# A change to a kernel

A Trainium2 kernel in raw Bass. Each change is traced through the code before it is run; then its result is given, and at the end why.

## The inputs

From the reference program:

~~~python
D_MODEL = 1024
BATCH = 1
SEQ = 1024
DEPTH = 1
MIX_WIDTH = D_MODEL
ATT_WIDTH = MIX_WIDTH // 2
RNN_WIDTH = MIX_WIDTH - ATT_WIDTH
N_ATT_HEADS = 4
ATT_HEAD_DIM = ATT_WIDTH // N_ATT_HEADS
QK_DIM = ATT_HEAD_DIM // 2
N_RNN_BLOCKS = 8
RNN_BLOCK = RNN_WIDTH // N_RNN_BLOCKS
CONV_WIDTH = 4
LRU_C = 8.0
N_GROUPS = 4
EXPERTS_PER_GROUP = 8
N_EXPERTS = N_GROUPS * EXPERTS_PER_GROUP
TOP_K = 2
EXPERT_FF = D_MODEL // 2
Q_BLOCK = 128
MOE_CHUNK = 128
NORM_EPS = 1e-6
HEAD_NORM_EPS = 1e-5
IN_COLS = 3 * ATT_WIDTH + 2 * RNN_WIDTH
kernel_name = 'hymba_diffattn_rglru_hiermoe'
_drawn_inputs = setup_inputs
def setup_inputs(seed: int = 0) -> dict:
    key = jax.random.key(seed)
    ks = jax.random.split(key, 24)
    f32 = jnp.float32
    nrm = lambda k, shape, scale: jax.random.normal(k, shape, f32) * scale
    u = jax.random.uniform(ks[12], (DEPTH, RNN_WIDTH), f32, 0.9, 0.999)
    sa = u ** (1.0 / LRU_C)
    return {
        'x': jax.random.normal(ks[0], (BATCH, SEQ, D_MODEL), f32),
        'mix_norm_w': 1.0 + nrm(ks[1], (DEPTH, D_MODEL), 0.02),
        'w_in': nrm(ks[2], (DEPTH, D_MODEL, IN_COLS), D_MODEL ** -0.5),
        'lambda_q1': nrm(ks[3], (DEPTH, QK_DIM), 0.1),
        'lambda_k1': nrm(ks[4], (DEPTH, QK_DIM), 0.1),
        'lambda_q2': nrm(ks[5], (DEPTH, QK_DIM), 0.1),
        'lambda_k2': nrm(ks[6], (DEPTH, QK_DIM), 0.1),
        'head_norm_w': 1.0 + nrm(ks[7], (DEPTH, ATT_HEAD_DIM), 0.02),
        'conv_w': nrm(ks[8], (DEPTH, CONV_WIDTH, RNN_WIDTH), CONV_WIDTH ** -0.5),
        'conv_b': nrm(ks[9], (DEPTH, RNN_WIDTH), 0.01),
        'w_rgate': nrm(ks[10], (DEPTH, N_RNN_BLOCKS, RNN_BLOCK, RNN_BLOCK), RNN_BLOCK ** -0.5),
        'b_rgate': nrm(ks[11], (DEPTH, RNN_WIDTH), 0.01),
        'w_igate': nrm(ks[13], (DEPTH, N_RNN_BLOCKS, RNN_BLOCK, RNN_BLOCK), RNN_BLOCK ** -0.5),
        'b_igate': nrm(ks[14], (DEPTH, RNN_WIDTH), 0.01),
        'lru_lambda': jnp.log(sa) - jnp.log1p(-sa),
        'w_out': nrm(ks[15], (DEPTH, MIX_WIDTH, D_MODEL), MIX_WIDTH ** -0.5),
        'ffn_norm_w': 1.0 + nrm(ks[16], (DEPTH, D_MODEL), 0.02),
        'w_router_group': nrm(ks[17], (DEPTH, D_MODEL, N_GROUPS), D_MODEL ** -0.5),
        'b_router_group': nrm(ks[18], (DEPTH, N_GROUPS), 0.01),
        'w_router_expert': nrm(ks[19], (DEPTH, D_MODEL, N_EXPERTS), D_MODEL ** -0.5),
        'b_router_expert': nrm(ks[20], (DEPTH, N_EXPERTS), 0.01),
        'w_exp_gate': nrm(ks[21], (DEPTH, N_EXPERTS, D_MODEL, EXPERT_FF), D_MODEL ** -0.5),
        'w_exp_up': nrm(ks[22], (DEPTH, N_EXPERTS, D_MODEL, EXPERT_FF), D_MODEL ** -0.5),
        'w_exp_down': nrm(ks[23], (DEPTH, N_EXPERTS, EXPERT_FF, D_MODEL), EXPERT_FF ** -0.5),
        'final_norm_w': 1.0 + nrm(jax.random.fold_in(key, 99), (D_MODEL,), 0.02),
    }
def setup_inputs(seed=0):
    import zlib
    import numpy as np
    out = dict(_drawn_inputs(seed))
    spreads = {}
    factors = {'lambda_q2': 35.024,
     'b_rgate': 35.199,
     'b_igate': 33.283,
     'b_router_group': 3.235,
     'b_router_expert': 4.45,
     'final_norm_w': 8.156}
    for name, (base, spread) in spreads.items():
        noise = np.random.default_rng([zlib.crc32(name.encode()), seed]).standard_normal(out[name].shape)
        drawn = base * np.exp(spread * noise) if base else spread * noise
        out[name] = __import__('jax').numpy.asarray(drawn.astype(out[name].dtype))
    for name, factor in factors.items():
        out[name] = (out[name] * factor).astype(out[name].dtype)
    return out
~~~

## The kernel

This version passes the check below. Parts that the changes do not touch are left out, as marked.

~~~python
from contextlib import ExitStack
import concourse.bass as bass
from concourse import mybir
P = 128
F32 = mybir.dt.float32
F32R = mybir.dt.float32r
I32 = mybir.dt.int32
U32 = mybir.dt.uint32
ALU = mybir.AluOpType
ACT = mybir.ActivationFunctionType
AX = mybir.AxisListType
SEQ = 1024
D = 1024
KT = D // P
TT = SEQ // P
HALF = 512
HEADS = 4
DH = 128
QK = 64
CT = 4
# ... lines 21 to 23 left out
NG = 4
# ... lines 25 to 28 left out
NX = SEQ * 2 // P - 1
# ... lines 30 to 34 left out
        self.eng, self.own = eng, own
# ... lines 36 to 41 left out
        self.sem, self.count = sem, 0
def span(start, n):
    return slice(start, start + n) if isinstance(start, int) else bass.ds(start, n)
def split_products(pe, out, lh, ll, rh, rl, start, stop):
    nc_mm = pe.matmul
    for o, h in zip(out, range(len(out))):
        nc_mm(o, lh, rh[h], start=start, stop=False)
    for o, h in zip(out, range(len(out))):
        nc_mm(o, lh, rl[h], start=False, stop=False)
    for o, h in zip(out, range(len(out))):
        last = nc_mm(o, ll, rh[h], start=False, stop=stop)
    return last
# ... lines 54 to 56 left out
    at = (f % 2) * HALF + (f // 2 + 1) * P
    return slice(at, at + P)
ROW_WIDTH = [(TT - s) * P for s in range(TT)]
def score_products(pe, ps_s, q_of, k_of, s):
    qt = slice((TT - 1 - s) * P, (TT - s) * P)
    for lo in range(0, ROW_WIDTH[s], HALF):
        cols = slice(lo, min(lo + HALF, ROW_WIDTH[s]))
        for n, (q_part, k_part) in enumerate(((0, 0), (0, 1), (1, 0))):
            for c in range(2):
                rows = slice(QK * c, QK * c + QK)
                mm = pe.matmul(ps_s[c][:, cols], q_of(q_part, rows, qt), k_of(k_part, rows, cols),
                               start=n == 0, stop=n == 2)
    return mm
def project_and_recur(nc, io, persist):
    mixT, qkvT, ident = persist["mixT"], persist["qkvT"], persist["ident"]
    with ExitStack() as ctx:
        sb = lambda name, shape, dt=F32: ctx.enter_context(nc.sbuf_tensor(name, shape, dt))
        sem = lambda name: ctx.enter_context(nc.semaphore(name))
# ... lines 75 to 79 left out
        q_parts, k_parts = persist["q_parts"], persist["k_parts"]
# ... lines 81 to 88 left out
        prob, ahead_raw, ahead_first = (persist[n] for n in ("prob", "ahead_raw", "ahead_first"))
# ... lines 90 to 93 left out
        rows = sb("rows", [32, P])
# ... lines 95 to 98 left out
        ps = [ctx.enter_context(nc.psum_tensor(f"ps_proj{n}", [P, 2, HALF], F32)) for n in range(2)]
        ps_t = [ctx.enter_context(nc.psum_tensor(f"ps_turn{n}", [P, 2, HALF], F32)) for n in range(2)]
# ... lines 101 to 287 left out
        def _(dve):
# ... lines 289 to 298 left out
            def low(i, c):
                dve.wait_ge(hi_out, i * 2 + (c + 1))
                at = span(i * 2 * P + c * P, P)
# ... lines 302 to 312 left out
            def convolve(t):
# ... lines 314 to 317 left out
                for back in (1, 2, 3):
                    at = t + 4 * (3 - back)
# ... lines 320 to 402 left out
            dve.tensor_tensor(ahead_first[1], ahead_raw, ahead_first[0].bitcast(F32), ALU.subtract).then_inc(low_here, 1)
        @block.tensor
        def _(pe):
# ... lines 406 to 415 left out
            def part(n, c, h, ks):
# ... lines 417 to 429 left out
            pe.transpose(ps_t[0][:, 0, 0:32], rows[:, :], ident[0:32, 0:32]).then_inc(chan_t, 1)
# ... lines 431 to 449 left out
            for c in range(2):
                part(c + 1, c, 1, range(KT)).then_inc(proj_done, 1)
# ... lines 452 to 455 left out
            for j in range(TT):
                out = ps[j % 2][:, (j // 2) % 2]
                pe.wait_ge(proj_out, 11 if j == 0 else max(12, 9 + j))
                for k in range(KT):
# ... lines 460 to 463 left out
                    mm = pe.matmul(out, hT_lo[:, k, tokens], wv_hi[:, :, k], start=False, stop=k == KT - 1)
                mm.then_inc(proj_done, 1)
                if FIRST_AT <= j < FIRST_AT + EARLY:
                    pe.wait_ge(first_split, 2)
                    pe.wait_ge(gates_read, CT + 1)
                    need(pe, first_read, 2 * (j - FIRST_AT))
                    score_products(pe, [bank[:, :, :].rearrange("p a n -> p (a n)") for bank in ps_t],
                                   lambda part, rows, cols: q_parts[rows, 0, part, cols],
                                   lambda part, rows, cols: k_parts[rows, 0, part, cols], j - FIRST_AT).then_inc(first_scores, 1)
AHEAD = 4 * (HEADS - 1)
def attend(nc, io, persist):
    mixT, qkvT, ident, head_ss = (persist[n] for n in ("mixT", "qkvT", "ident", "head_ss"))
    with ExitStack() as ctx:
        sb = lambda name, shape, dt=F32: ctx.enter_context(nc.sbuf_tensor(name, shape, dt))
        sem = lambda name: ctx.enter_context(nc.semaphore(name))
        q_parts, k_parts = persist["q_parts"], persist["k_parts"]
        v_nat = persist["v_nat"]
        hT_hi, hT_lo = persist["hT"]
        prob, ahead_raw, ahead_first = (persist[n] for n in ("prob", "ahead_raw", "ahead_first"))
        raw_here, high_here, low_here = (persist[n] for n in ("raw_here", "high_here", "low_here"))
        attT = qkvT[:, 6]
        ahead_w = nc.alloc_sbuf_tensor_at("ahead_w", [P, 2, 2, KT, P], F32R, offset=persist["raw_at"])
# ... lines 486 to 494 stand in the diff
        bias_ready = persist["bias_ready"]
        ahead_done = sem("ahead_done")
# ... lines 497 to 499 left out
        scores_read = sem("scores_read")
# ... lines 501 to 511 left out
        width = [(TT - s) * P for s in range(TT)]
# ... lines 513 to 519 left out
        def behind(h, s, k):
            head, e = (h, s - k) if s >= k else (h - 1, s - k + TT)
# ... lines 522 to 524 left out
        def part_of(parts, buffer, part, rows=slice(0, P), cols=slice(0, SEQ)):
            return parts[rows, span(buffer, 1), part, cols].rearrange("p o n -> p (o n)")
        def ahead_weight(f):
            return ahead_first if f == 0 else [ahead_w[:, f % 2, side] for side in range(2)]
        def ahead_home(g, part):
            parts = (q_parts, k_parts)[g // 2 % 2]
            return parts[:, (g // 4 + 1) % 2, part, g % 2 * HALF:(g % 2 + 1) * HALF]
# ... lines 532 to 537 stand in the diff
            for f in range(2, AHEAD // 2):
                sp.wait_ge(low_here, f)
# ... lines 540 to 546 stand in the diff
            for h in range(1, HEADS):
                pool.wait_ge(bias_ready, h)
                if h > 1:
# ... lines 550 to 555 stand in the diff
                step = h * TT + s
                if at := behind(h, s, 3):
                    n, head, e = at
                    act.wait_ge(pv_done, n + 1)
                    act.activation(mixT[:, head + 4, tile_of[e] * P:tile_of[e] * P + P], ps_o[:, 0:DH], ACT.Copy,
                                   scale=inv_sum[:, e, 0:1]).then_inc(out_scaled, 1)
                if at := behind(h, s, 2):
                    n, head, e = at
                    act.wait_ge(turned, n + 1)
                    need(act, pv_done, n)
                    act.activation(attT[:, 0:width[e]], ps_t[:, 0:width[e]], ACT.Copy).then_inc(turned_out, 1)
                if at := behind(h, s, 0):
                    n, head, e = at
                    for c in range(2):
                        act.wait_ge(scores_read, 2 * n + c + 3)
# ... lines 571 to 574 left out
                if (g := LAST_AT.get(step)) is not None:
                    act.wait_ge(ahead_done, g + 1)
                    need(act, scores_done, g // 4 * TT)
                    act.activation(ahead_home(g, 0), ps_a[:, :], ACT.Copy).then_inc(ahead_high, 1)
                if f := SPLIT_AT.get(step):
# ... lines 580 to 585 stand in the diff
                    need(act, out_squared, n - 1)
                    act.activation(junk[:, n % 2], mixT[:, head + 4, tile_of[e] * P:tile_of[e] * P + P], ACT.Square,
                                   accum_out=head_ss[:, span(head * TT + tile_of[e], 1)]).then_inc(out_squared, 1)
# ... lines 589 to 591 left out
        def _(dve):
            link = Link(dve, dve_own)
            dve.sem_inc(scores_read, 2 + 2 * EARLY)
            dve.sem_inc(att_ready, EARLY)
            def emit(h, s):
                step = h * TT + s
                if (g := LAST_AT.get(step - 1)) is not None:
                    dve.wait_ge(ahead_high, g + 1)
                    dve.tensor_tensor(ahead_home(g, 1), ps_a[:, :], ahead_home(g, 0).bitcast(F32),
                                      ALU.subtract).then_inc(ahead_out, 1)
                if at := behind(h, s, 0):
                    n, head, e = at
                    if s == 0:
                        dve.wait_ge(bias_ready, h + 1)
# ... lines 606 to 612 stand in the diff
                    dve.wait_ge(exp_done, n + 1)
                    link(dve.reciprocal(inv_sum[:, e, :], row_sum[:, e, :]))
                    link(dve.scalar_tensor_tensor(out=coef[:, e:e + 1], in0=row_sum[:, e, 0:1], scalar=lam[:, 5:6],
                                                  in1=inv_sum[:, e, 1:2], op0=ALU.mult, op1=ALU.mult))
                    dve.scalar_tensor_tensor(out=prob[:, n % 3, 0, 0:width[e]], in0=prob[:, n % 3, 1, 0:width[e]],
                                             scalar=coef[:, e:e + 1], in1=prob[:, n % 3, 0, 0:width[e]],
                                             op0=ALU.mult, op1=ALU.add).then_inc(att_ready, 1)
                if f := SPLIT_AT.get(step):
                    dve.wait_ge(high_here, f + 1)
                    dve.tensor_tensor(ahead_weight(f)[1], ahead_raw, ahead_weight(f)[0].bitcast(F32),
                                      ALU.subtract).then_inc(low_here, 1)
            pipeline(emit)
        @block.tensor
        def _(pe):
            pe.sem_inc(scores_done, EARLY)
            chunks = [(g, k) for g in range(AHEAD) for k in range(KT)]
            def scores(h, s):
                if s == 0:
# ... lines 631 to 637 stand in the diff
                high, low = ahead_weight(g // 2)
                if k == 0:
                    pe.wait_ge(low_here, g // 2 + 1)
                    need(pe, ahead_out, g)
                tokens = slice(g % 2 * HALF, (g % 2 + 1) * HALF)
                mm = split_products(pe, [ps_a[:, :]], high[:, k], low[:, k], [hT_hi[:, k, tokens]], [hT_lo[:, k, tokens]],
                                    k == 0, k == KT - 1)
                if k == KT - 1:
                    mm.then_inc(ahead_done, 1)
            def emit(h, s):
                if behind(h, s, 0):
                    scores(h, s)
                if at := behind(h, s, 3):
                    n, head, e = at
                    pe.wait_ge(turned_out, n + 1)
                    need(pe, out_scaled, n)
                    for k in range(TT - e):
                        mm = pe.matmul(ps_o[:, 0:DH], attT[:, k * P:(k + 1) * P],
                                       v_nat[:, k, head * DH:(head + 1) * DH],
                                       start=k == 0, stop=k == TT - e - 1)
                    mm.then_inc(pv_done, 1)
                if at := behind(h, s, 2):
                    n, head, e = at
                    pe.wait_ge(att_ready, n + 1)
                    need(pe, turned_out, n)
# ... lines 663 to 668 stand in the diff
def need(eng, sem, value):
    if not isinstance(value, int) or value > 0:
        eng.wait_ge(sem, value)
TILES = range(TT)
KB = 1024
def by_expert(cols):
# ... lines 675 to 677 left out
def mix_and_route(nc, io, persist, ctx):
    mixT, ident, head_ss, head_w = (persist[n] for n in ("mixT", "ident", "head_ss", "head_w"))
    entries, gates, extra, m = (persist[n] for n in ("entries", "gates", "extra", "main_sems"))
    hn_d, x2_d, qkvT = (persist[n] for n in ("hn_d", "x2_d", "qkvT"))
    sb = lambda name, shape, dt=F32: ctx.enter_context(nc.sbuf_tensor(name, shape, dt))
    sem = lambda name: ctx.enter_context(nc.semaphore(name))
# ... lines 684 to 728 left out
    persist["entry5"], persist["y_entry5"] = sb("entry5", [P, 2], I32), sb("y_entry5", [P, 2], I32)
    at = persist["moe_at"] = (nc.sbuf_base + 63) // 128 * 128 + 64
# ... lines 731 to 744 stand in the diff
    over = here("over", [P, NE, TT - 1], 113)
    before_wide = here("before_wide", [P, 2 * TT, NE], 100)
    before = here("before", [P, NX, NE], 102)
    persist["x5_sb"] = here("x5_sb", [P, 2, D], 104)
    ps_y = persist["ps"][0:2]
    ps_h = persist["ps"][2]
    ps_c, ps_r = (persist["ps"][3][:, a] for a in range(2))
    AT_LOGITS, AT_POS, AT_ENTRY = 0, 64, 128
    small_in = sem("small_in")
    x_in = [sem(f"x3_in{n}") for n in range(2)]
    x2_out = [sem(f"x2_out{n}") for n in range(2)]
    hn_out = [sem(f"hn_out{n}") for n in range(2)]
# ... lines 757 to 768 stand in the diff
    hn_ready = sem("hn_ready")
    x2_turned = sem("x2_turned")
# ... lines 771 to 790 left out
    k_order = [4, 5, 6, 7, 0, 1, 2, 3]
    def sync(sp):
# ... lines 793 to 805 left out
        for n in TILES:
            if n + 2 < TT:
                load_x(n + 2)
            if n == TT - 1:
                sp.wait_ge(c_split, 2 * TT)
                for half in range(2):
                    load_gate_up(sp, io, persist, m, expert_of(1), 1, half)
            sp.wait_ge(x2_ready, n + 1)
            sp.dma_start(x2_d[n * P:(n + 1) * P, :], x2_sb[:, n % 2]).then_inc(x2_out[n % 2], 16)
# ... lines 815 to 825 left out
    def gpsimd(pool):
# ... lines 827 to 834 left out
        pool.iota(entry[:, :, :], [[SEQ, 2], [P, TT]], base=1, channel_multiplier=1, **f).then_inc(set_up, 1)
# ... lines 836 to 842 left out
    def scalar(act):
        link = Link(act, act_own)
        def c_rnn(n):
            need(act, y_done, n - 1)
            act.activation(c_hi[:, n % 2, 4:8], mixT[:, 0:4, n * P:(n + 1) * P], ACT.Copy).then_inc(c_high, 1)
        def c_heads(n):
            act.wait_ge(c_turned, n + 1)
# ... lines 850 to 856 stand in the diff
            link(act.activation(hn_sb[:, n % 2], x2_sb[:, n % 2], ACT.Square, accum_out=stat[:, 0, n:n + 1]))
            act.activation(stat[:, 1, n:n + 1], stat[:, 0, n:n + 1], ACT.Sqrt, bias=eps[:, 1:2],
                           scale=1.0 / D).then_inc(root_ready, 1)
        def turned(n):
            act.wait_ge(x2_turned, n + 1)
# ... lines 862 to 880 stand in the diff
        turned(TT - 1)
    def gate_parts(act):
# ... lines 883 to 886 left out
    def vector(dve):
        link = Link(dve, dve_own)
        dve.wait_ge(persist["wout_in"], 32)
        link(dve.tensor_scalar(head_w[:, :], head_w[:, :], 1.0 - LAM_INIT, None, ALU.mult))
        def heads(n):
            need(dve, c_turned, n - 1)
            for h in range(HEADS):
                ins = dve.scalar_tensor_tensor(out=heads_n[:, n % 2, h * DH:(h + 1) * DH],
                                               in0=mixT[:, 4 + h, n * P:(n + 1) * P],
                                               scalar=head_r[:, h * TT + n:h * TT + n + 1], in1=head_w[:, :],
                                               op0=ALU.mult, op1=ALU.mult)
            ins.then_inc(heads_ready, 1)
        def rest_rnn(n):
            dve.wait_ge(c_high, n * 2 + 1)
# ... lines 901 to 914 stand in the diff
            dve.wait_ge(x_in[n % 2], n // 2 * 16 + 16)
            need(dve, x2_out[n % 2], n // 2 * 16)
            need(dve, x2_turned, n - 1)
            dve.tensor_tensor(x2_sb[:, n % 2], ps_y[n % 2][:, :, :].rearrange("p a n -> p (a n)"), x_sb[:, n % 2],
                              ALU.add).then_inc(x2_ready, 1)
# ... lines 920 to 963 left out
        def enter(n):
# ... lines 965 to 967 left out
                dve.sem_inc(entered, 1)
                return
# ... lines 970 to 985 stand in the diff
            dve.tensor_scalar(by_chunk(w_rt[:, k, NG:]), by_expert(w_rt_in[:, k, NG:]), norm_t[:, k:k + 1], None,
                              ALU.mult)
# ... lines 988 to 990 left out
        dve.wait_ge(set_up, 13)
        for n in range(TT + 1):
# ... lines 993 to 1000 stand in the diff
                if n > 1:
                    locate(n - 2)
                    enter(n - 2)
                if n + 1 < TT:
                    rest_rnn(n + 1)
                    rest_heads(n + 1)
# ... lines 1007 to 1037 left out
        dve.tensor_tensor(gates[:, 1, :], gates[:, 1, :], diff[:, 0, :], ALU.subtract).then_inc(gates_ready, 1)
# ... lines 1039 to 1076 left out
                                      op0=ALU.mult, op1=ALU.add))
        dve.tensor_copy(extra[:, 0:NX], slot_f[:, 0, 0:NX]).then_inc(extras_listed, 1)
    def tensor(pe):
# ... lines 1080 to 1096 stand in the diff
        def turn_x2(n):
            pe.wait_ge(x2_ready, n + 1)
            need(pe, x2T_ready, n)
            for k in range(KT):
                mm = pe.transpose(ps_h[:, k // 4, (k % 4) * P:(k % 4 + 1) * P], x2_sb[:, n % 2, k * P:(k + 1) * P], ident[:, :])
            mm.then_inc(x2_turned, 1)
        def router(n):
# ... lines 1104 to 1108 left out
            for k in range(KT):
                mm = pe.matmul(ps_r[:, AT_LOGITS:AT_LOGITS + NG + NE], x2T[:, n % 2, k], w_rt[:, k], start=k == 0, stop=k == KT - 1)
            mm.then_inc(routed, 1)
# ... lines 1112 to 1116 left out
            pe.matmul(ps_r[:, AT_POS:AT_POS + NE], earlier[:, :], both[:, :], start=False, stop=True).then_inc(counted, 1)
        def gather_entries(n):
            for w in range(2):
# ... lines 1120 to 1143 stand in the diff
        def idle_products(times):
            for _ in range(times):
                pe.matmul(ps_y[1][:, 1, 0:P], ident[:, :], ident[:, :], start=True, stop=True)
# ... lines 1147 to 1157 left out
    def overflow_products(pe):
        pe.wait_ge(placed, 2 * TT + 1)
        for n in range(2 * TT):
            mm = pe.matmul(ps_r[:, AT_ENTRY:AT_ENTRY + NX], at_extra[:, n], in_extra[:, n], start=n == 0, stop=n == 2 * TT - 1)
        mm.then_inc(found_sums, 1)
# ... lines 1163 to 1169 left out
    if isinstance(s, int) and s in (0, NE):
# ... lines 1171 to 1205 left out
def experts(nc, io, persist, ctx):
# ... lines 1207 to 1210 left out
    at = persist["moe_at"]
    here = lambda name, shape, kb, dt=F32: nc.alloc_sbuf_tensor_at(name, shape, dt, offset=at + kb * KB)
    sem = lambda name: ctx.enter_context(nc.semaphore(name))
# ... lines 1214 to 1238 left out
    def high(act, q, n, r, u, par):
        if n is not None:
            need(act, q.units_done, n - (RING - 1))
        act.activation(two(w_hi, r), raw_unit(u, par), ACT.Copy).then_inc(q.split_high, 1)
# ... lines 1243 to 1266 left out
    def turn_x(pe, q, par):
        for k in range(KT):
            mm = pe.transpose(ps_t[:, k // 4, (k % 4) * P:(k % 4 + 1) * P], x_sb[:, par, k * P:(k + 1) * P], ident[:, :])
        mm.then_inc(q.x_turned, 1)
    def turn_first(pe):
        for k in range(KT):
            mm = pe.transpose(ps_t[:, k // 4, (k % 4) * P:(k % 4 + 1) * P], x_sb[:, 0, k * P:(k + 1) * P], ident[:, :])
# ... lines 1274 to 1302 left out
    def turn_h(pe, q, n):
        pe.wait_ge(q.h_ready, n + 1)
        for f in range(FT):
            mm = pe.transpose(ps_t[:, 0, f * P:(f + 1) * P], h_sb[:, f * P:(f + 1) * P], ident[:, :])
# ... lines 1307 to 1321 left out
    AHEAD = 4
# ... lines 1323 to 1340 left out
    def load_steps(sp, emit):
        at = lambda s: expert_of(s) if s < NE else None
# ... lines 1343 to 1350 left out
        return (u if isinstance(s, int) and s in (0, NE) else u - FT) % RING
    def more_chunks(eng, body, after=None, ahead=None):
# ... lines 1353 to 1363 left out
    def sync(sp):
        def emit(s, half, par, down_of, gate_up_of):
            if has(s, -2):
                for part in range(2):
                    sp.wait_ge(m.split_low, unit_number(s, (part + 1) * KT // 2))
# ... lines 1369 to 1390 left out
    def gpsimd(pool):
        def step(n, par):
# ... lines 1393 to 1397 left out
        pool.indirect_dma_start(out=x_sb[:, 0], out_offset=None, in_=hn_rows,
                                in_offset=bass.IndirectOffsetOnAxis(ap=entries[:, 0:1], axis=0),
                                bounds_check=2 * SEQ - 1, oob_is_err=False).then_inc(m.x_in[0], 16)
# ... lines 1401 to 1408 left out
        for n in range(NE - 4, NE):
            pool.wait_ge(m.y_ready, n + 1)
            pool.indirect_dma_start(out=y_d, in_=y_sb[:, n % 2], in_offset=None,
                                    out_offset=bass.IndirectOffsetOnAxis(ap=entries[:, n:n + 1], axis=0),
                                    bounds_check=2 * SEQ - 1, oob_is_err=False).then_inc(m.y_out[n % 2], 16)
# ... lines 1414 to 1419 left out
    def scalar(act):
# ... lines 1421 to 1424 left out
        def emit(s, half, par):
            for u in range(UNITS):
                if u == x_unit(s) and has(s):
# ... lines 1428 to 1439 stand in the diff
                ending = isinstance(s, int) and s == NE
                if u == KT + 2 and ending:
# ... lines 1442 to 1461 left out
        def chunk(j):
            x_high(act, x, j, 0)
            for part in range(2):
                act.wait_ge(x.gu_in[0][part], j * 32 + 32)
# ... lines 1466 to 1572 left out
def combine(nc, io, persist, out, ctx):
    gates, stat, eps, at = (persist[n] for n in ("gates", "stat", "norm_eps", "moe_at"))
    x2_sb = x2_all(persist)
# ... lines 1576 to 1578 left out
    sem = lambda name: ctx.enter_context(nc.semaphore(name))
# ... lines 1580 to 1591 left out
    ident, ps = persist["ident"], persist["ps"]
# ... lines 1593 to 1615 left out
    def load_again(sp):
        sp.dma_start(x2_sb, persist["x2_d"].rearrange("(t p) n -> p t n", p=P)).then_inc(again_in, 16)
# ... lines 1618 to 1648 left out
    def sums(pe):
# ... lines 1650 to 1655 left out
        def weighed(t):
            pe.wait_ge(y_in[t], 32)
            for h in range(2):
                mm = pe.matmul(bank_of[t][:, h], gate_at[:, t // 2], y_second[:, t, h * HALF:(h + 1) * HALF],
                               start=False, stop=True)
            mm.then_inc(sums_done, 1)
# ... lines 1662 to 1686 left out
    def squares(act):
        link = Link(act, act_own)
        link(act.activation(stat[:, 1, 0:1], eps, ACT.Sqrt))
        for t in TILES:
            act.wait_ge(sums_done if t in bank_of else sum_ready, t // 2 + 1)
            link(act.activation(y_second[:, t], summed(t), ACT.Square, accum_out=stat[:, 0, t:t + 1]))
            act.activation(stat[:, 1, t:t + 1], stat[:, 0, t:t + 1], ACT.Sqrt, bias=eps,
                           scale=1.0 / D).then_inc(root_ready, 1)
    return dict(load_x2=load_x2, let_go=let_go, load_first=load_first, load_second=load_second, load_again=load_again, store=store, await_again=await_again, sums=sums,
                add_first=add_first, add_again=add_again, finish=finish, squares=squares)
def build(nc, io, out):
    with ExitStack() as ctx:
        persist = {
            "ident": ctx.enter_context(nc.sbuf_tensor("ident", [P, P], F32)),
        }
        persist["head_ss"] = ctx.enter_context(nc.sbuf_tensor("head_ss", [P, HEADS * TT], F32))
        persist["head_w"] = ctx.enter_context(nc.sbuf_tensor("head_w", [P, DH], F32))
        persist["gates"] = ctx.enter_context(nc.sbuf_tensor("gates", [P, 2, TT], F32))
# ... lines 1705 to 1708 left out
        persist["lam_loaded"] = ctx.enter_context(nc.semaphore("lam_loaded"))
        persist["bias_ready"] = ctx.enter_context(nc.semaphore("bias_ready"))
        persist["extra"] = ctx.enter_context(nc.sbuf_tensor("extra", [P, NX + 1], I32))
        persist["x2_d"] = nc.dram_tensor("x2_d", (SEQ, D), F32).ap()
        persist["hn_d"] = nc.dram_tensor("hn_d", (2, SEQ, D), F32).ap()
        persist["y_d"] = nc.dram_tensor("y_d", (2 * SEQ, D), F32).ap()
# ... lines 1715 to 1721 stand in the diff
        persist["v_nat"] = qkvT[:, 8:12].rearrange("p t n -> p (t n)").rearrange("p (k n) -> p k n", n=HALF)
        persist["prob"] = nc.alloc_sbuf_tensor_at("prob", [P, 3, 2, SEQ], F32, offset=nc.sbuf_base - 12 * SEQ * 4)
        persist["ahead_raw"] = qkvT[:, 7].rearrange("p (k n) -> p k n", n=P)
        for name in ("raw_here", "high_here", "low_here"):
            persist[name] = ctx.enter_context(nc.semaphore(name))
        mix_at = persist["mix_at"] = nc.sbuf_base
        persist["wout_at"] = mix_at + 76672
        with nc.sbuf_tensor("mixT", [P, 2 * CT, SEQ], F32) as mixT:
            persist["mixT"] = mixT
            parts_at = persist["parts_at"] = nc.sbuf_base
            with nc.sbuf_tensor("q_parts", [P, 2, 2, SEQ], F32R) as q_parts, \
                    nc.sbuf_tensor("k_parts", [P, 2, 2, SEQ], F32R) as k_parts:
                persist["q_parts"], persist["k_parts"] = q_parts, k_parts
                persist["ahead_first"] = [k_parts[:, 1, side].rearrange("p (k n) -> p k n", n=P) for side in range(2)]
# ... lines 1736 to 1746 stand in the diff
                persist["tail"] = combine(nc, io, persist, out, moe)
                moving = experts(nc, io, persist, moe)
                block = moe.enter_context(nc.Block("moe"))
# ... lines 1750 to 1778 left out
    arrays, io = {}, {}
# ... lines 1780 to 1782 left out
        io[name] = nc.dram_tensor(f"in_{name}", a.shape, mybir.dt.from_np(a.dtype), kind="ExternalInput").ap()
# ... lines 1784 to 1787 left out
~~~

## The check

Each version is built for the chip and then run in the instruction-level simulator with its race detector on. The run must end, and the outputs must be finite and agree with the reference within bounds. A version can fail by a data race, a semaphore race, a deadlock, NaN or inf, wrong values, a read of memory that it has not written, or a refusal by the build. The simulator fills memory that was never written with NaN and refuses most reads of bytes that still belong to an earlier tile. The race detector takes semaphore waits and drains, with what follows from them, as order. Queue order serves between TensorE's matmuls and transposes, except in the row-tile case below; on another engine it does not order a compute instruction's write after an earlier compute instruction's read, whatever the distance. It also counts as data races, when nothing orders them, two engines on one PSUM bank and 32-partition quadrant, reads included; two matmuls from different row tiles of one tiling mode into one bank and quadrant; and two Pool instructions in which different Q7 cores both read or both write the same 16 partitions, the cores being counted from each operand's start partition. A wait on an engine's compute instruction covers its earlier compute instructions. Most reads of SBUF or PSUM bytes last written under another tensor's name are refused, padding included.

## Change 1, to the kernel above

~~~diff
--- before.py
+++ after.py
@@ -486,9 +486,16 @@
         bias_odd = nc.alloc_sbuf_tensor_at("bias_odd", [P, SEQ], F32, offset=persist["free_at"])
         junk = nc.alloc_sbuf_tensor_at("junk", [P, 2, DH], F32, offset=persist["free_at"] + SEQ * 4)
         bias = [persist["bias8"][:, :], bias_odd[:, :]]
+        moe_at = persist["wout_at"] - 32 * KB
         wout_raw = persist["wout_raw"] = nc.alloc_sbuf_tensor_at("wout_raw", [P, KT, D], F32, offset=persist["wout_at"])
+        wout_lo = persist["wout_lo"] = nc.alloc_sbuf_tensor_at("wout_lo", [P, KT, D], F32R, offset=persist["wout_at"])
+        rnn_hi = persist["rnn_hi"] = nc.alloc_sbuf_tensor_at("wout_rnn_hi", [P, CT, D], F32R, offset=moe_at + 64 * KB)
+        c_hi = persist["c_hi"] = nc.alloc_sbuf_tensor_at("c_hi", [P, 2, KT, P], F32R, offset=moe_at + 24 * KB)
+        c_lo = persist["c_lo"] = nc.alloc_sbuf_tensor_at("c_lo", [P, 2, KT, P], F32R, offset=moe_at + 92 * KB)
+        wout_rnn_in, wout_high, wout_split, c_high, c_split = (
+            persist[n] for n in ("wout_rnn_in", "wout_high", "wout_split", "c_high", "c_split"))
         neg_max, row_sum, inv_sum, coef, lam = (persist[n] for n in ("neg_max", "row_sum", "inv_sum", "coef", "lam"))
-        ps_s = [ctx.enter_context(nc.psum_tensor(f"ps_s{c}", [P, SEQ], F32)) for c in range(2)]
+        ps_s = [bank[:, :, :].rearrange("p a n -> p (a n)") for bank in persist["ps_first"]]
         ps_t = ctx.enter_context(nc.psum_tensor("ps_t", [P, SEQ], F32))
         ps_o = ctx.enter_context(nc.psum_tensor("ps_o", [P, HALF], F32))
         ps_a = ctx.enter_context(nc.psum_tensor("ps_a", [P, HALF], F32))
@@ -532,6 +539,13 @@
         CHUNKS_AT = [0, 0] + [KT] * 4 + [KT // 2] * 16
         ends = [sum(CHUNKS_AT[:n + 1]) // KT - 1 if sum(CHUNKS_AT[:n + 1]) % KT == 0 else None for n in range(len(CHUNKS_AT))]
         LAST_AT = {n: g for n, g in enumerate(ends) if CHUNKS_AT[n]}
+        LAST = (HEADS - 1) * TT
+        WOUT_AT = {LAST + 3 + k: k for k in range(CT)}
+        MIX_AT = {**{LAST + 5 + k: (0, k) for k in range(CT)}, LAST + TT + 2: (1, 0)}
+        def score_banks(h, s):
+            if h == HEADS - 1 and s >= TT // 2:
+                return [ps_s[1][:, c * HALF:(c + 1) * HALF] for c in range(2)]
+            return [ps_s[c][:, :] for c in range(2)]
         SPLIT_AT = {2: 1, 4: 2, TT - 1: 3, TT + 4: 4, 2 * TT - 1: 5}
         @block.sync
         def _(sp):
@@ -540,7 +554,9 @@
                 sp.dma_start(ahead_raw, w_cols[:, :, ahead_cols(f)]).then_inc(raw_here, 16)
             sp.dma_start(persist["head_w"][:, :], io["head_norm_w"][0].partition_broadcast(P)).then_inc(persist["wout_in"], 16)
             sp.wait_ge(ahead_done, AHEAD)
-            sp.dma_start(wout_raw[:, :, :], io["w_out"][0].rearrange("(k p) n -> p k n", p=P)).then_inc(persist["wout_in"], 16)
+            w_rows = io["w_out"][0].rearrange("(k p) n -> p k n", p=P)
+            sp.dma_start(wout_raw[:, CT:], w_rows[:, CT:]).then_inc(wout_rnn_in, 16)
+            sp.dma_start(wout_raw[:, 0:CT], w_rows[:, 0:CT]).then_inc(persist["wout_in"], 16)
         @block.gpsimd
         def _(pool):
             pool.sem_clear(persist["project_sems"])
@@ -550,6 +566,14 @@
                     pool.wait_ge(scores_read, 2 * (h - 1) * TT + 2)
                 pool.tensor_scalar(bias[h % 2], bias[(h - 1) % 2], 2.0 ** (-8.0 / HEADS), 1.0,
                                    ALU.mult, ALU.mult).then_inc(bias_ready, 1)
+            for n in range(2):
+                pool.wait_ge(c_high, n + 1)
+                pool.tensor_tensor(c_lo[:, n, CT:], mixT[:, 0:CT, n * P:(n + 1) * P], c_hi[:, n, CT:].bitcast(F32),
+                                   ALU.subtract).then_inc(c_split, 1)
+            for k in range(CT):
+                pool.wait_ge(wout_high, k + 1)
+                pool.tensor_tensor(wout_lo[:, CT + k], wout_raw[:, CT + k], rnn_hi[:, k].bitcast(F32),
+                                   ALU.subtract).then_inc(wout_split, 1)
         @block.scalar
         def _(act):
             def emit(h, s):
@@ -580,6 +604,13 @@
                     act.wait_ge(raw_here, 16 * f + 16)
                     need(act, ahead_done, 2 * f - 2 if f > 2 else 0)
                     act.activation(ahead_weight(f)[0], ahead_raw, ACT.Copy).then_inc(high_here, 1)
+                if step in (LAST + 1, LAST + 2):
+                    n = step - LAST - 1
+                    act.wait_ge(ahead_done, AHEAD)
+                    act.activation(c_hi[:, n, CT:], mixT[:, 0:CT, n * P:(n + 1) * P], ACT.Copy).then_inc(c_high, 1)
+                if (k := WOUT_AT.get(step)) is not None:
+                    act.wait_ge(wout_rnn_in, 16)
+                    act.activation(rnn_hi[:, k], wout_raw[:, CT + k], ACT.Copy).then_inc(wout_high, 1)
                 if at := behind(h, s, 4):
                     n, head, e = at
                     act.wait_ge(out_scaled, n + 1)
@@ -606,7 +637,7 @@
                     dve.wait_ge(scores_done, n + 1)
                     b = bias[head % 2][:, SEQ - width[e]:SEQ]
                     for c in range(2):
-                        dve.tensor_tensor_reduce(prob[:, n % 3, c, 0:width[e]], ps_s[c][:, 0:width[e]], b, -(QK ** -0.5),
+                        dve.tensor_tensor_reduce(prob[:, n % 3, c, 0:width[e]], score_banks(head, e)[c][:, 0:width[e]], b, -(QK ** -0.5),
                                                  3e38, ALU.add, ALU.min, neg_max[:, e, c:c + 1]).then_inc(scores_read, 1)
                 if at := behind(h, s, 1):
                     n, head, e = at
@@ -631,7 +662,7 @@
                     pe.wait_ge(ahead_out, 4 * h)
                 pe.wait_ge(scores_read, 2 * (h * TT + s) + 2)
                 own = h % 2
-                mm = score_products(pe, ps_s, lambda part, rows, cols: part_of(q_parts, own, part, rows, cols),
+                mm = score_products(pe, score_banks(h, s), lambda part, rows, cols: part_of(q_parts, own, part, rows, cols),
                                     lambda part, rows, cols: part_of(k_parts, own, part, rows, cols), s)
                 mm.then_inc(scores_done, 1)
             def project_ahead(g, k):
@@ -663,6 +694,16 @@
                     for k in range(TT - e):
                         mm = pe.transpose(ps_t[:, k * P:(k + 1) * P], prob[:, n % 3, 0, k * P:(k + 1) * P], ident[:, :])
                     mm.then_inc(turned, 1)
+                if (at := MIX_AT.get(h * TT + s)) is not None:
+                    n, k = at
+                    if n:
+                        pe.wait_ge(scores_read, 2 * HEADS * TT + 2)
+                    pe.wait_ge(c_split, n + 1)
+                    pe.wait_ge(wout_split, k + 1)
+                    split_products(pe, [ps_s[n][:, g * HALF:(g + 1) * HALF] for g in range(2)],
+                                   c_hi[:, n, CT + k], c_lo[:, n, CT + k],
+                                   [rnn_hi[:, k, g * HALF:(g + 1) * HALF] for g in range(2)],
+                                   [wout_lo[:, CT + k, g * HALF:(g + 1) * HALF] for g in range(2)], k == 0, False)
                 for _ in range(CHUNKS_AT[h * TT + s] if h * TT + s < len(CHUNKS_AT) else 0):
                     project_ahead(*chunks.pop(0))
             pipeline(emit)
@@ -731,14 +772,13 @@
     here = lambda name, shape, kb, dt=F32: nc.alloc_sbuf_tensor_at(name, shape, dt, offset=at + kb * KB)
     wout_raw, hn_sb = persist["wout_raw"], qkvT[:, KT:KT + 2]
     x2T = qkvT[:, KT + 2:KT + 4].rearrange("p b (k n) -> p b k n", n=P)
-    wout_hi = here("wout_hi", [P, KT, D], 0, F32R)
+    heads_hi, rnn_hi = here("wout_heads_hi", [P, CT, D], 0, F32R), persist["rnn_hi"]
+    wout_hi = lambda k: heads_hi[:, k] if k < CT else rnn_hi[:, k - CT]
     assert at + 32 * KB == persist["wout_at"]
-    wout_lo = here("wout_lo", [P, KT, D], 32, F32R)
-    c_hi = here("c_hi", [P, 2, KT, P], 64, F32R)
-    c_lo = here("c_lo", [P, 2, KT, P], 72, F32R)
+    wout_lo, c_hi, c_lo = (persist[n] for n in ("wout_lo", "c_hi", "c_lo"))
     heads_n = here("heads_n", [P, 2, HEADS * DH], 80)
     x_sb = here("x_sb", [P, 2, D], 84)
-    x2_sb = here("x2_sb", [P, 2, D], 92)
+    x2_sb = here("x2_sb", [P, 2, D], 16)
     norm_w = here("ffn_w", [P, D], 100)
     at_place = here("at_place", [P, 2, P], 112)
     at_extra = here("at_extra", [P, 2 * TT, P], 48)
@@ -757,12 +797,9 @@
     persist["x2_out"], persist["hn_out"] = x2_out, hn_out
     set_up = sem("set_up3")
     head_root = sem("head_root")
-    wout_high = sem("wout_high")
-    wout_split = sem("wout_split")
+    wout_high, wout_split, c_high, c_split = (persist[n] for n in ("wout_high", "wout_split", "c_high", "c_split"))
     heads_ready = sem("heads_ready")
     c_turned = sem("c_turned")
-    c_high = sem("c_high")
-    c_split = sem("c_split")
     y_done = sem("y_done")
     x2_ready = sem("x2_ready")
     root_ready = sem("root3_ready")
@@ -850,7 +887,7 @@
             act.activation(c_hi[:, n % 2, 0:4], ps_c.rearrange("p (k n) -> p k n", n=P), ACT.Copy).then_inc(c_high, 1)
         def w_high(ks):
             for k in ks:
-                act.activation(wout_hi[:, k], wout_raw[:, k], ACT.Copy).then_inc(wout_high, 1)
+                act.activation(wout_hi(k), wout_raw[:, k], ACT.Copy).then_inc(wout_high, 1)
         def norm(n):
             act.wait_ge(x2_ready, n + 1)
             need(act, hn_out[n % 2], n // 2 * 32)
@@ -862,19 +899,19 @@
             need(act, routed, n - 1)
             act.activation(x2T[:, n % 2], ps_h[:, :, :].rearrange("p a (k n) -> p (a k) n", n=P),
                            ACT.Copy).then_inc(x2T_ready, 1)
-        c_rnn(0)
-        act.wait_ge(persist["wout_in"], 32)
-        w_high(k_order[0:1])
         act.wait_ge(set_up, 2)
         act.activation(head_r[:, :], head_ss[:, :], ACT.Sqrt, bias=eps[:, 0:1], scale=1.0 / DH).then_inc(head_root, 1)
-        w_high(k_order[1:3])
+        act.wait_ge(persist["wout_in"], 32)
+        w_high(range(0, 2))
         c_heads(0)
-        w_high(k_order[3:])
+        w_high(range(2, 3))
+        c_heads(1)
+        w_high(range(3, CT))
         for n in TILES:
             if n:
                 norm(n - 1)
                 turned(n - 1)
-            if n + 1 < TT:
+            if 0 < n < TT - 1:
                 c_rnn(n + 1)
                 c_heads(n + 1)
         norm(TT - 1)
@@ -901,14 +938,14 @@
             dve.tensor_tensor(c_lo[:, n % 2, 4:8], mixT[:, 0:4, n * P:(n + 1) * P],
                               c_hi[:, n % 2, 4:8].bitcast(F32), ALU.subtract).then_inc(c_split, 1)
         def rest_heads(n):
-            dve.wait_ge(c_high, n * 2 + 2)
+            dve.wait_ge(c_high, n + 3 if n < 2 else n * 2 + 2)
             dve.tensor_tensor(c_lo[:, n % 2, 0:4], ps_c.rearrange("p (k n) -> p k n", n=P),
                               c_hi[:, n % 2, 0:4].bitcast(F32), ALU.subtract).then_inc(c_split, 1)
         def w_low(js):
             for j in js:
                 k = k_order[j]
                 dve.wait_ge(wout_high, j + 1)
-                dve.tensor_tensor(wout_lo[:, k], wout_raw[:, k], wout_hi[:, k].bitcast(F32),
+                dve.tensor_tensor(wout_lo[:, k], wout_raw[:, k], wout_hi(k).bitcast(F32),
                                   ALU.subtract).then_inc(wout_split, 1)
         def residual(n):
             dve.wait_ge(y_done, n + 1)
@@ -970,16 +1007,16 @@
             link(dve.tensor_scalar(empty[:, :], found[:, :], 0.0, 4.0 * SEQ, ALU.is_equal, ALU.mult))
             dve.scalar_tensor_tensor(out=entries[:, 0:NE], in0=found[:, :], scalar=-1.0, in1=empty[:, :],
                                      op0=ALU.add, op1=ALU.add).then_inc(entered, 1)
-        rest_rnn(0)
-        w_low(range(0, 1))
         dve.wait_ge(head_root, 1)
         link(dve.reciprocal(head_r[:, :], head_r[:, :]))
         heads(0)
-        w_low(range(1, 3))
+        heads(1)
+        w_low(range(CT, CT + 1))
         rest_heads(0)
-        w_low(range(3, 5))
-        heads(1)
-        w_low(range(5, KT))
+        w_low(range(CT + 1, CT + 2))
+        w_low(range(CT + 2, CT + 3))
+        rest_heads(1)
+        w_low(range(CT + 3, KT))
         dve.wait_ge(small_in, 96)
         for k in range(KT):
             dve.tensor_scalar(w_rt[:, k, 0:NG], w_rt_in[:, k, 0:NG], norm_t[:, k:k + 1], None, ALU.mult)
@@ -993,8 +1030,6 @@
             if n:
                 residual(n - 1)
             if n == 0:
-                rest_rnn(1)
-                rest_heads(1)
                 heads(2)
             elif n < TT:
                 normed(n - 1)
@@ -1080,17 +1115,17 @@
         def mix(n, js):
             for j in js:
                 k = k_order[j]
-                if n == 0:
+                if n == 0 or (n == 1 and j < CT):
                     pe.wait_ge(wout_split, j + 1)
                 mm = split_products(pe, [ps_y[n % 2][:, h] for h in range(2)],
                                     c_hi[:, n % 2, k], c_lo[:, n % 2, k],
-                                    [wout_hi[:, k, h * HALF:(h + 1) * HALF] for h in range(2)],
+                                    [wout_hi(k)[:, h * HALF:(h + 1) * HALF] for h in range(2)],
                                     [wout_lo[:, k, h * HALF:(h + 1) * HALF] for h in range(2)],
                                     j == 0, j == KT - 1)
             return mm
         def turn_heads(n):
             pe.wait_ge(heads_ready, n + 1)
-            need(pe, c_split, 2 * n)
+            need(pe, c_split, 2 * n + 1 if n == 1 else 2 * n)
             for h in range(HEADS):
                 mm = pe.transpose(ps_c[:, h * DH:(h + 1) * DH], heads_n[:, n % 2, h * DH:(h + 1) * DH], ident[:, :])
             mm.then_inc(c_turned, 1)
@@ -1120,24 +1155,33 @@
                 pe.wait_ge(placed, 2 * n + w + 1)
                 mm = pe.matmul(ps_r[:, AT_ENTRY:AT_ENTRY + NE], at_place[:, w], chunk_has[:, w], start=w == 0, stop=w == 1)
             mm.then_inc(found_sums, 1)
+        mix(1, range(1, 3))
+        turn_heads(0)
+        mix(1, range(3, 4))
         for n in TILES:
-            pe.wait_ge(c_split, 2 * n + 1)
-            need(pe, x2_ready, n - 1)
-            mix(n, range(0, 1))
+            if n > 1:
+                pe.wait_ge(c_split, 2 * n + 1)
+                need(pe, x2_ready, n - 1)
+                mix(n, range(0, 2))
             if n == 0:
-                turn_heads(0)
-            mix(n, range(1, 2))
+                pe.wait_ge(c_split, 3)
+                mix(0, range(4, 5))
             if n:
                 turn_x2(n - 1)
             if n > 1:
                 rank(n - 2)
-            mix(n, range(2, 4))
-            if n + 1 < TT:
+                mix(n, range(2, 4))
+            if n == 0:
+                turn_heads(1)
+            elif n + 1 < TT:
                 turn_heads(n + 1)
             if n > 1:
                 gather_entries(n - 2)
-            pe.wait_ge(c_split, 2 * n + 2)
-            mix(n, range(4, 5))
+                pe.wait_ge(c_split, 2 * n + 2)
+                mix(n, range(4, 5))
+            if n == 1:
+                pe.wait_ge(c_split, 4)
+                mix(1, range(4, 5))
             if n:
                 router(n - 1)
             mix(n, range(5, KT)).then_inc(y_done, 1)
@@ -1428,12 +1472,11 @@
                     if isinstance(s, int) and s == 0:
                         persist["gate_parts"](act)
                         first_high(act)
+                        for n in range(2):
+                            act.wait_ge(persist["x2_out"][n], 16 * (TT // 2))
                     else:
                         x_high(act, m, s, par)
                 if u == silu_unit(s) and has(s, 1):
-                    if isinstance(s, int) and s == 1:
-                        for n in range(2):
-                            act.wait_ge(persist["x2_out"][n], 16 * (TT // 2))
                     act.wait_ge(m.units_done, unit_number(s - 1, KT))
                     need(act, m.h_ready, s - 1)
                     silu(act, m, 1 - par)
@@ -1715,7 +1758,8 @@
         persist["entries"] = ctx.enter_context(nc.sbuf_tensor("entries", [P, CHUNKS], I32))
         persist["act_own"] = Own(ctx.enter_context(nc.semaphore("act_own")))
         persist["dve_own"] = Own(ctx.enter_context(nc.semaphore("dve_own")))
-        persist["wout_in"] = ctx.enter_context(nc.semaphore("wout_in"))
+        for name in ("wout_in", "wout_rnn_in", "wout_high", "wout_split", "c_high", "c_split"):
+            persist[name] = ctx.enter_context(nc.semaphore(name))
         persist["main_sems"] = StepSems(lambda name: ctx.enter_context(nc.semaphore(name)), "main", 2)
         qkvT = ctx.enter_context(nc.sbuf_tensor("qkvT", [P, 12, SEQ], F32))
         persist["qkvT"] = qkvT
@@ -1736,11 +1780,13 @@
                 persist["scratch"] = [nc.alloc_sbuf_tensor_at(f"scratch{n}", [P, 2, SEQ], F32, offset=parts_at + n * 4 * SEQ * 4)
                                       for n in range(2)]
                 project_and_recur(nc, io, persist)
+                persist["ps_first"] = [ctx.enter_context(nc.psum_tensor(f"ps_moe{n}", [P, 2, HALF], F32)) for n in range(2)]
                 attend(nc, io, persist)
             gate_up_0 = qkvT[:, 0:KT].rearrange("p t n -> p (t n)").rearrange("p (w k n) -> p w k n", w=2, k=KT)
             gate_up_1 = nc.alloc_sbuf_tensor_at("gate_up_1", [P, 2, KT, FF], F32, offset=mix_at)
             with ExitStack() as moe:
-                persist["ps"] = [moe.enter_context(nc.psum_tensor(f"ps_moe{n}", [P, 2, HALF], F32)) for n in range(4)]
+                persist["ps"] = persist["ps_first"] + [
+                    moe.enter_context(nc.psum_tensor(f"ps_moe{n}", [P, 2, HALF], F32)) for n in range(2, 4)]
                 mixing = mix_and_route(nc, io, persist, moe)
                 down_1 = nc.alloc_sbuf_tensor_at("down_1", [P, FT, D], F32, offset=persist["moe_at"] + 64 * KB)
                 persist["gu_raw"], persist["d_raw"] = [gate_up_0, gate_up_1[:, :, :, :]], [qkvT[:, KT:KT + FT], down_1[:, :, :]]
~~~

### Trace

1. The diff in order.
 - attend: `wout_lo`, `rnn_hi`, `c_hi`, `c_lo` at fixed offsets. `ps_s` becomes views of `ps_first`.
 - Tables `WOUT_AT`, `MIX_AT` and `score_banks`.
 - Sync: w_out is split into two DMAs on `wout_rnn_in` and `wout_in`.
 - Pool: `c_lo` for tiles 0 and 1, and four `wout_lo` blocks.
 - ACT: `c_hi` at steps 25 and 26, `rnn_hi` at 27 to 30.
 - DVE and PE use `score_banks`. PE adds early mix products.
 - mix_and_route: `heads_hi` at 0 KB, `x2_sb` moved to 16 KB, semaphores shared, all engine orders changed.
 - experts: the `x2_out` wait moves to step 0.
 - build: five more persistent semaphores, PSUM pairs 0 and 1 allocated before attend.

2. Addresses. `wout_at` = mix_at + 76672, so moe_at = mix_at + 43904, and the kept assertion `at + 32 * KB == persist["wout_at"]` ties both. From mix_at: mixT 0..32768, q_parts to 49152, k_parts to 65536. New `c_hi` is 68480..76672, `wout_lo` 76672..109440, `rnn_hi` 109440..125824, `c_lo` 138112..146304. None touches mixT or the q/k parts, which head 3 still reads. Do they hit `bias_odd`, `junk`, `bias8` or the statistics? `free_at` and the allocations of `bias8` and the statistics are in left-out lines, so the printed code shows no overlap. For hT and `ahead_w`, ACT does `act.wait_ge(ahead_done, AHEAD)` before `c_hi`; Pool follows `c_high`; `rnn_hi` follows a DMA issued after the same wait. Those readers are finished.

3. PSUM space in attend: two pairs are 4 banks, `ps_t` 2, `ps_o` 1, `ps_a` 1: 8 in all. In moe the pairs persist and two more make 8. Each `HALF` slice is 512 fp32, one bank.

4. `score_banks` in head 3. Step 27 (s=3) has width 640 and uses both pairs. Step 28 (s=4) has width 512 and puts c=0 and c=1 in the two banks of pair 1. These are row tiles 0:64 and 64:128, still in different banks. The c=0 bank was written at step 27 by the other row tile; PE first waits `scores_read` for 2*28+2 = 58, which DVE reaches only after reading both results of step 27. DVE picks the same bank from `head, e`. No collision results.

5. Early mix. `MIX_AT` gives steps 29..32 for (0, 0..3) and 34 for (1, 0). At 29, pair 0 was last read for step 27, covered by the wait at 28; scores 29..31 use pair 1. At 34 PE waits `scores_read` 2*4*8+2 = 66, exactly the final count: the initial `2 + 2 * EARLY` plus two for each of the other 32 - EARLY steps. Is step 34 emitted? The existing stage `behind(h, s, 4)` must handle n=31 at step 35, so the drain passes 34.

6. Can PE step 29 starve? Chunks are 4*8 + 16*4 = 96 = 12*8, finished at step 21, so `ahead_done` reaches 12 before step 25. Pool needs `c_high` 1 and 2 from ACT steps 25 and 26, then `wout_high` 1 from ACT step 27. ACT step 27 waits for pv 24 and turn 25, both emitted by PE by step 27. For k=3, ACT step 30 feeds PE step 32. Pool's last bias wait is `scores_read` 34, long met. The chain advances.

7. Pool operands: all SBUF, partition start 0, fp32 inputs and an fp32r result, no PSUM. Each core keeps its own partitions, and successive instructions write distinct columns. The `wout_lo` write covers exactly the `wout_raw` block it reads, after ACT's copy signalled `wout_high`. Later readers use the name `wout_lo`. Closed.

8. Accumulation. Tile 0 starts at k=0, with k order 4,5,6,7 as in `k_order`. `start` is true only on each bank's first product, `stop` false. By the Trainium skill's PSUM page the bits persist until a `first_mm` in that bank × quadrant; none comes, since moe continues with j=4. Tile 1 does j=0 in attend, then j=1,2,3 before the loop. Could `idle_products`, which starts afresh in `ps_y[1]`, wreck it? Its definition stands after the loop, so its calls do too.

9. Semaphore counts entering moe: `c_high` 2, `c_split` 2, `wout_high` 4, `wout_split` 4. ACT: w_high for k=0,1 gives 5,6; c_heads(0) gives `c_high` 3; w_high k=2 gives 7; c_heads(1) gives 4; w_high k=3 gives 8. DVE: low j=4, rest_heads(0) (waits 3, gives `c_split` 3), lows 5 and 6, rest_heads(1) (waits 4, gives 4), low 7. PE: turn_heads(0), wait `c_split` 3, j=4, turn_heads(1) needing 3, then j=5..7. c_heads(1) needs only turn_heads(1), which needs only `wout_split` 5 and `c_split` 3. There is no cycle.

10. `ps_c` reuse: turn_heads(1) after `c_split` 3, which follows ACT's read through `c_high`; turn_heads(2) needs 4. Tile 1's j=4 waits 4. Tile 2: c_rnn(2) needs `y_done` 1 and gives `c_high` 5; rest_rnn waits 5 and gives `c_split` 5; PE waits 2*2+1 = 5. The last trip, n=7, has 15 and 16, so the sync wait at `2 * TT` still means everything. For n=2 PE also waits `x2_ready` 1 before restarting `ps_y[0]`. heads(2) waits `c_turned` 1 before reusing buffer 0.

11. Do different engines feed one counter ambiguously? Pool's increments of `c_split` and `wout_split` fall in attend, and PE waits for both `c_split` increments and all four `wout_split` there. DVE's fall in the later block. ACT alone raises `c_high` and `wout_high`. `wout_in` still totals 32. `project_sems` belong to the previous phase, while the shared ones are allocated persistently before it.

12. Overlays in moe: `heads_hi` 0..16, `x2_sb` 16..24, `c_hi` 24..32, `wout_lo` 32..64, `rnn_hi` 64..80, heads_n 80..84, x 84..92, `c_lo` 92..100. These are disjoint. `down_1` at 64..80 formerly covered `c_hi` and `c_lo`, read by PE through tile 7; `rnn_hi` has the same last reader, so a guard that sufficed covers it.

13. `x2_sb` now lies where expert work buffers may be. Its DMA reads end with `x2_out` 16*4 = 64 on each, and ACT waits for both at step 0 after `first_high`. Is a write to 16..24 KB made before that, by `first_high` or a unit before `x_unit(0)`? The offsets and `x_unit` are left out; nothing printed shows one. Later split buffers depend on ACT. At 92..100, silu waits `units_done`, hence PE is past every mix, so the old wait there is not needed.

14. Weighing: counts, bank use and order all close on printed lines. The riskiest new access is ACT's first `c_hi` write during attend, closed for hT and `ahead_w` by `act.wait_ge(ahead_done, AHEAD)`. The leftover risk is a race over a hidden overlay. The forecast is a pass.

Verdict before the run: it passes the check (chance of passing: 77 in 100).

### Result

The version passed the check.

## Why change 1 passed

A near version read memory that it had not written, or went out of bounds:

~~~text
RuntimeError: Attempt to read data for psum tensor ps_moe1 (id: 11) accessed memory that's potentially conflicting with
  - ps_s1 (line 498, 
~~~

From that version to this one:

~~~diff
--- before.py
+++ after.py
@@ -496,5 +496,5 @@
             persist[n] for n in ("wout_rnn_in", "wout_high", "wout_split", "c_high", "c_split"))
         neg_max, row_sum, inv_sum, coef, lam = (persist[n] for n in ("neg_max", "row_sum", "inv_sum", "coef", "lam"))
-        ps_s = [ctx.enter_context(nc.psum_tensor(f"ps_s{c}", [P, SEQ], F32)) for c in range(2)]
+        ps_s = [bank[:, :, :].rearrange("p a n -> p (a n)") for bank in persist["ps_first"]]
         ps_t = ctx.enter_context(nc.psum_tensor("ps_t", [P, SEQ], F32))
         ps_o = ctx.enter_context(nc.psum_tensor("ps_o", [P, HALF], F32))
@@ -1781,9 +1781,11 @@
                                       for n in range(2)]
                 project_and_recur(nc, io, persist)
+                persist["ps_first"] = [ctx.enter_context(nc.psum_tensor(f"ps_moe{n}", [P, 2, HALF], F32)) for n in range(2)]
                 attend(nc, io, persist)
             gate_up_0 = qkvT[:, 0:KT].rearrange("p t n -> p (t n)").rearrange("p (w k n) -> p w k n", w=2, k=KT)
             gate_up_1 = nc.alloc_sbuf_tensor_at("gate_up_1", [P, 2, KT, FF], F32, offset=mix_at)
             with ExitStack() as moe:
-                persist["ps"] = [moe.enter_context(nc.psum_tensor(f"ps_moe{n}", [P, 2, HALF], F32)) for n in range(4)]
+                persist["ps"] = persist["ps_first"] + [
+                    moe.enter_context(nc.psum_tensor(f"ps_moe{n}", [P, 2, HALF], F32)) for n in range(2, 4)]
                 mixing = mix_and_route(nc, io, persist, moe)
                 down_1 = nc.alloc_sbuf_tensor_at("down_1", [P, FT, D], F32, offset=persist["moe_at"] + 64 * KB)
~~~

The weakest place is the partial sum that crosses from `attend` into `mix_and_route`. `MIX_AT` leaves rnn products k=0..3 in pair 0 and k=0 in pair 1; `tensor` opens with `mix(1, range(1, 3))`, whose `j == 0` start flag is false, so it adds to what the bank holds.

The checker's rule, from the task and the message, is that most reads of bytes last written under another tensor's name are refused. The near version wrote the products through `ps_s1` and continued through `ps_moe1`; the printed part of its message names those two. The access is likely that first accumulation, since tile 1 is the first touched in the later block; the message shows no instruction.

In the passing version `persist["ps_first"]` is allocated as `ps_moe0` and `ps_moe1` on the outer `ctx` before `attend`. `ps_s` is a view of it, and `persist["ps"]` begins with the same two tensors.

The sums start only after the score reads of their banks: the wait on `scores_read` 58 before step 28 covers pair 0, and 2 * 4 * 8 + 2 = 66 covers pair 1. The values then survive because `score_banks` keeps steps 28 to 31 off pair 0, and no scores follow step 31. By the Trainium skill's PSUM page the written bits stay set until a `first_mm` in that bank and quadrant, and none falls between. The near version on a chip: not run.

The trace in hindsight. The forecast was right. Steps 3, 5 and 8 carry it: persistent pairs, score reads finished, no fresh start before the sum continues. They never test the tensor name in PSUM, which is what the near version broke.

Step 9 is false in "which needs only `wout_split` 5 and `c_split` 3": `turn_heads(1)` also waits for `heads_ready` 2. That comes from `heads(1)`, which DVE issues before `w_low(range(CT, CT + 1))`, so no cycle appears. Step 1 is false in "all engine orders changed": in `mix_and_route` the diff reorders only `scalar`, `vector` and `tensor`, and leaves `sync` and `gpsimd` as they were.

Steps 2, 12 and 13 rest on left-out offsets and guards (`free_at`, the expert buffers), and step 5 on the unprinted `pipeline`. The pass settles these in the simulator only.

To carry over. When an accumulation begun in one phase is continued in the next, check that both phases use one PSUM tensor that stays allocated across them, and that no start flag touches its banks in between.
